# A change to a kernel

A Trainium2 kernel in Tile. Each change is traced through the code before it is run; then its result is given, and at the end why.

## The inputs

From the reference program:

~~~python
D_MODEL = 1024
BATCH = 1
SEQ = 512
DEPTH = 1
HEAD_DIM = 64
DIFF_HEADS = 4
DIFF_QK = 2 * HEAD_DIM
DIFF_V = 2 * HEAD_DIM
DIFF_WIDTH = DIFF_HEADS * DIFF_V
SWA_Q_HEADS = 8
SWA_KV_HEADS = 2
SWA_GROUP = SWA_Q_HEADS // SWA_KV_HEADS
SWA_WIDTH = SWA_Q_HEADS * HEAD_DIM
WINDOW = 128
BLOCK = 128
MIX_WIDTH = DIFF_WIDTH + SWA_WIDTH
N_ATT_HEADS = SWA_Q_HEADS + DIFF_HEADS
COL_DQ = DIFF_HEADS * DIFF_QK
COL_DK = DIFF_HEADS * DIFF_QK
COL_DV = DIFF_HEADS * DIFF_V
COL_SQ = SWA_Q_HEADS * HEAD_DIM
COL_SK = SWA_KV_HEADS * HEAD_DIM
COL_SV = SWA_KV_HEADS * HEAD_DIM
IN_WIDTH = COL_DQ + COL_DK + COL_DV + COL_SQ + COL_SK + COL_SV
SPLITS = (COL_DQ, COL_DQ + COL_DK, COL_DQ + COL_DK + COL_DV, COL_DQ + COL_DK + COL_DV + COL_SQ, COL_DQ + COL_DK + COL_DV + COL_SQ + COL_SK)
PEER_HEADS = 8
N_KEYS = 128
N_EXPERTS = N_KEYS * N_KEYS
PEER_QUERY = 256
PEER_HALF = PEER_QUERY // 2
PEER_TOPK = 16
PEER_CHUNK = 128
LN_EPS = 1e-5
DEEPNORM_ALPHA = (2 * DEPTH) ** 0.25
def setup_inputs(seed: int = 0) -> dict:
    key = jax.random.key(seed)
    ks = jax.random.split(key, 20)
    f32 = jnp.float32
    def nrm(k, shape, s):
        return jax.random.normal(k, shape, f32) * s
    col = jnp.arange(IN_WIDTH)
    is_v = ((col >= SPLITS[1]) & (col < SPLITS[2])) | (col >= SPLITS[4])
    col_scale = jnp.where(is_v, DEEPNORM_BETA, 1.0).astype(f32)
    L, D = DEPTH, D_MODEL
    return {
        "x": nrm(ks[0], (BATCH, SEQ, D), 1.0),
        "c": nrm(ks[1], (BATCH, D), 1.0),
        "w_ada": nrm(ks[2], (L, D, 6 * D), D ** -0.5),
        "b_ada": nrm(ks[3], (L, 6 * D), 0.01),
        "w_in": nrm(ks[4], (L, D, IN_WIDTH), D ** -0.5) * col_scale,
        "lambda_q1": nrm(ks[5], (L, HEAD_DIM), 0.1),
        "lambda_k1": nrm(ks[6], (L, HEAD_DIM), 0.1),
        "lambda_q2": nrm(ks[7], (L, HEAD_DIM), 0.1),
        "lambda_k2": nrm(ks[8], (L, HEAD_DIM), 0.1),
        "subln_g": 1.0 + nrm(ks[9], (L, DIFF_V), 0.02),
        "sinks": nrm(ks[10], (L, SWA_Q_HEADS), 0.5),
        "w_out": nrm(ks[11], (L, MIX_WIDTH, D), MIX_WIDTH ** -0.5 * DEEPNORM_BETA),
        "ln1_g": 1.0 + nrm(ks[12], (L, D), 0.02),
        "ln1_b": nrm(ks[13], (L, D), 0.02),
        "w_pq": nrm(ks[14], (L, D, PEER_HEADS * PEER_QUERY), D ** -0.5),
        "sub_keys": nrm(ks[15], (L, PEER_HEADS, 2, N_KEYS, PEER_HALF), PEER_HALF ** -0.5),
        "u_tab": nrm(ks[16], (L, N_EXPERTS, D), D ** -0.5 * DEEPNORM_BETA),
        "v_tab": nrm(ks[17], (L, N_EXPERTS, D), DEEPNORM_BETA),
        "ln2_g": 1.0 + nrm(ks[18], (L, D), 0.02),
        "ln2_b": nrm(ks[19], (L, D), 0.02),
    }
def setup_inputs(seed=0):
    import zlib
    import numpy as np
    out = dict(_drawn_inputs(seed))
    spreads = {}
    factors = {'b_ada': 4.283,
     'lambda_q1': 8.0,
     'lambda_k1': 3.389,
     'lambda_q2': 4.881,
     'lambda_k2': 6.329,
     'subln_g': 7.271,
     'sinks': 5.878,
     'ln2_g': 2.909,
     'ln2_b': 2.842}
    for name, (base, spread) in spreads.items():
        noise = np.random.default_rng([zlib.crc32(name.encode()), seed]).standard_normal(out[name].shape)
        drawn = base * np.exp(spread * noise) if base else spread * noise
        out[name] = __import__('jax').numpy.asarray(drawn.astype(out[name].dtype))
    for name, factor in factors.items():
        out[name] = (out[name] * factor).astype(out[name].dtype)
    return out
~~~

## The kernel

This version passes the check below.

~~~python
import math
from contextlib import ExitStack
import numpy as np
import concourse.bass as bass
import concourse.tile as tile
from concourse import mybir
from concourse.masks import make_identity
from concourse._compat import with_exitstack
F32 = mybir.dt.float32
F32R = mybir.dt.float32r
BF = mybir.dt.bfloat16
I32 = mybir.dt.int32
U32 = mybir.dt.uint32
AF = mybir.ActivationFunctionType
OP = mybir.AluOpType
AX = mybir.AxisListType
P = 128
D = 1024
S = 512
NT = S // P
KB = D // P
H = 8
K16 = 16
NKEY = 128
DT = NT - 1
TD = DT * P
TG = 16
NTG = TD // TG
EPS = 1e-5
ALPHA = 2.0 ** 0.25
LAM0 = 0.8 - 0.6 * math.exp(-0.0)
LOWEST = -3.0e38
NB = 32
GB = 8
@with_exitstack
def layer(ctx: ExitStack, tc: tile.TileContext, A, out, dbg=None):
    nc = tc.nc
    dma = nc.sync.dma_start
    dbg = dbg or {}
    const = ctx.enter_context(tc.tile_pool(name="const", bufs=1))
    stream = ctx.enter_context(tc.tile_pool(name="stream", bufs=1))
    hpool = ctx.enter_context(tc.tile_pool(name="hpool", bufs=1))
    dram = ctx.enter_context(tc.tile_pool(name="dram", bufs=1, space=bass.MemoryType.DRAM))
    ident = const.tile([P, P], F32, name="ident")
    make_identity(nc, ident)
    iota = const.tile([P, P], F32, name="iota")
    dma(iota, A["iota"].partition_broadcast(P))
    mhalf = const.tile([P, 1], F32, name="mhalf")
    nc.vector.memset(mhalf, -0.5)
    modc = const.tile([P, 48], F32, name="modc")
    bada = const.tile([P, 48], F32, name="bada")
    dma(bada, A["b_ada"])
    x1_d = [dram.tile([P, D], F32, name=f"x1_d{t}") for t in range(NT)]
    h2_d = dram.tile([P, D], F32, name="h2_d")
    g2_d = dram.tile([1, D], F32, name="g2_d")
    a_d = [dram.tile([P, TD], F32, name=f"a_d{e}") for e in range(NB)]
    g_d = dram.tile([NTG, P, NKEY, TG], F32, name="g_d")
    def split(src, shape, eng_hi=None):
        hi = stream.tile(shape, F32R, name="hi", tag="hi", bufs=3)
        lo = stream.tile(shape, F32R, name="lo", tag="lo", bufs=3)
        nc.scalar.copy(hi, src)
        split.last = nc.vector.tensor_sub(lo, src, hi.bitcast(F32))
        return hi, lo
    def load_raw(src, shape):
        raw = stream.tile(shape, F32, name="raw", tag="raw", bufs=3)
        dma(raw, src)
        return raw
    def mm3(ps, lh, ll, rh, rl, first, last):
        nc.tensor.matmul(ps, lh, rh, start=first, stop=False)
        nc.tensor.matmul(ps, lh, rl, start=False, stop=False)
        nc.tensor.matmul(ps, ll, rh, start=False, stop=last)
    def rsqrt_eps(pool, src, n, scale=1.0):
        v = pool.tile([P, n], F32, name="rs_v", tag="rs_v", bufs=4)
        nc.vector.tensor_scalar(v, src, scale, EPS, op0=OP.mult, op1=OP.add)
        r = pool.tile([P, n], F32, name="rs_r", tag="rs_r", bufs=4)
        nc.gpsimd.tensor_tensor(r, v, mhalf.to_broadcast([P, n]), op=OP.pow)
        return r
    def normalize(pool, pre):
        st = pool.tile([P, 2, 6], F32, name="ln_st", tag="ln_st", bufs=2)
        for i in range(2):
            nc.vector.bn_stats(st[:, i, :], pre[:, i * 512:(i + 1) * 512])
        mv = pool.tile([P, 2], F32, name="ln_mv", tag="ln_mv", bufs=2)
        nc.vector.bn_aggr(mv, st)
        r = rsqrt_eps(pool, mv[:, 1:2], 1)
        nc.vector.tensor_scalar(pre, pre, mv[:, 0:1], r, op0=OP.subtract, op1=OP.mult)
    hh = hpool.tile([P, KB, S], F32R, name="hh", tag="hh")
    hl = hpool.tile([P, KB, S], F32R, name="hl", tag="hl")
    pro = ExitStack()
    psA = pro.enter_context(tc.tile_pool(name="psA", bufs=8, space=bass.MemoryType.PSUM))
    def bank(shape=None):
        t = psA.tile([P, 512], F32, name="bank", tag="bank", bufs=8)
        return t
    def row_of(pool, cols, name):
        row = pool.tile([P, D], F32, name=name, tag=name)
        for g in range(2):
            ps = bank()
            for i in range(4):
                k = g * 4 + i
                nc.tensor.matmul(ps[:, i * P:(i + 1) * P], cols[:, k:k + 1].to_broadcast([P, P]), ident,
                                 start=True, stop=True)
            nc.scalar.copy(row[:, g * 512:(g + 1) * 512], ps)
        return row
    at_stack = ExitStack()
    mixp = at_stack.enter_context(tc.tile_pool(name="mixp", bufs=1, reuse_waits="tile"))
    mh = mixp.tile([P, KB, S], F32R, name="mh")
    ml = mixp.tile([P, KB, S], F32R, name="ml")
    gp_stack = ExitStack()
    at = gp_stack.enter_context(tc.tile_pool(name="at", bufs=1, reuse_waits="tile"))
    pg = gp_stack.enter_context(tc.tile_pool(name="pg", bufs=1, reuse_waits="tile"))
    csil = pg.tile([P, D], F32, name="csil")
    dma(csil, A["c"].partition_broadcast(P))
    nc.scalar.activation(csil, csil, AF.Silu)
    scale1 = const.tile([P, KB], F32, name="scale1")
    scale2 = const.tile([P, KB], F32, name="scale2")
    def gemv(which, b):
        n = which * KB + b
        c1 = slice(n, n + 1)
        w = pg.tile([P, D], F32, name="wada", tag="wada", bufs=3)
        dma(w, A["w_adaT"][n])
        junk = pg.tile([P, D], F32, name="junk", tag="junk", bufs=1)
        nc.vector.scalar_tensor_tensor(junk, w, 1.0, csil, op0=OP.mult, op1=OP.mult, accum_out=modc[:, c1])
        if which in (1, 4):
            sc = scale1 if which == 1 else scale2
            nc.vector.tensor_scalar(sc[:, b:b + 1], modc[:, c1], bada[:, c1], 1.0, op0=OP.add, op1=OP.add)
        else:
            nc.vector.tensor_add(modc[:, c1], modc[:, c1], bada[:, c1])
    def rest_mod():
        for w in (2, 4, 3, 5):
            for b in range(KB):
                gemv(w, b)
                yield
    def cols(which):
        return modc[:, which * KB:(which + 1) * KB]
    def drain(g, n=None):
        i = 0
        while n is None or i < n:
            try:
                next(g)
            except StopIteration:
                return False
            i += 1
        return True
    rest = rest_mod()
    dvn = at.tile([P, NT, 640], F32, name="dvn")
    def proj_T(src, pool, name, tag, bufs):
        hi, lo = split(load_raw(src, [P, KB, P]), [P, KB, P])
        ps = bank()
        for k in range(KB):
            mm3(ps, hi[:, k, :], lo[:, k, :], hh[:, k, :], hl[:, k, :], k == 0, k == KB - 1)
            if k % 2:
                yield
        t = pool.tile([P, S], F32, name=name, tag=tag, bufs=bufs)
        nc.scalar.copy(t, ps)
        return t
    pe_order = ExitStack()
    pe_order.enter_context(tc.manual_schedule(engines={mybir.EngineType.PE}))
    pv = [bank() for _ in range(NT)]
    pt4 = [bank() for _ in range(4)]
    for c in range(4):
        for j in range(2):
            k = 2 * c + j
            gemv(1, k)
            gemv(0, k)
            xt = pg.tile([P, S], F32, name="xt", tag="xt", bufs=2)
            dma(xt, A["xT"][:, k, :])
            if j == 0:
                dv_hl = split(load_raw(A["w_dv"][c], [P, 2, 512]), [P, 2, 512])
                t4_hl = split(load_raw(A["w_k4"][c], [P, 2, 512]), [P, 2, 512])
            nc.vector.tensor_scalar(xt, xt, scale1[:, k:k + 1], modc[:, k:k + 1], op0=OP.mult, op1=OP.add)
            nc.scalar.copy(hh[:, k, :], xt)
            nc.vector.tensor_sub(hl[:, k, :], xt, hh[:, k, :].bitcast(F32))
            for t in range(NT):
                ts_ = slice(t * P, (t + 1) * P)
                mm3(pv[t], hh[:, k, ts_], hl[:, k, ts_], dv_hl[0][:, j, :], dv_hl[1][:, j, :], k == 0, k == KB - 1)
            for t in range(4):
                ts_ = slice(t * P, (t + 1) * P)
                mm3(pt4[t], t4_hl[0][:, j, ts_], t4_hl[1][:, j, ts_], hh[:, k, :], hl[:, k, :], k == 0, k == KB - 1)
    qk4 = []
    for t in range(4):
        q = at.tile([P, S], F32, name="qk", tag="qk", bufs=6)
        nc.scalar.copy(q, pt4[t])
        qk4.append(q)
    for t in range(NT):
        nc.scalar.copy(dvn[:, t, 0:512], pv[t])
    subg = at.tile([P, P], F32, name="subg")
    dma(subg, A["subln_g"].partition_broadcast(P))
    nc.vector.tensor_scalar_mul(subg, subg, 1.0 - LAM0)
    sink = at.tile([P, 8], F32, name="sink")
    dma(sink, A["sinks"].partition_broadcast(P))
    lv = at.tile([P, 4, 64], F32, name="lv")
    dma(lv, A["lam"].partition_broadcast(P))
    lj = at.tile([P, 64], F32, name="lj")
    ls = at.tile([P, 2], F32, name="ls")
    for i in range(2):
        nc.vector.scalar_tensor_tensor(lj, lv[:, 2 * i, :], 1.0, lv[:, 2 * i + 1, :], op0=OP.mult, op1=OP.mult,
                                       accum_out=ls[:, i:i + 1])
    nc.scalar.activation(ls, ls, AF.Exp)
    nlam = at.tile([P, 1], F32, name="nlam")
    nc.vector.scalar_tensor_tensor(nlam, ls[:, 1:2], -LAM0, ls[:, 0:1], op0=OP.add, op1=OP.subtract)
    def to_mix_T(k, m):
        ps = bank()
        for t in range(NT):
            nc.tensor.transpose(ps[:, t * P:(t + 1) * P], m[:, t, :], ident)
        nc.scalar.copy(mh[:, k, :], ps)
        nc.vector.tensor_sub(ml[:, k, :], ps, mh[:, k, :].bitcast(F32))
    def small(name, shape):
        return at.tile(shape, F32, name=name, tag=name, bufs=3)
    def diff_a(h, dq, dk):
        bias = at.tile([P, S], F32, name="dbias", tag="dbias", bufs=2)
        dma(bias, A["dbias"][h])
        mx, nmx, z, rz = (small(n, [P, 8]) for n in ("mx", "nmx", "z", "rz"))
        cc = small("cc", [P, NT])
        av = at.tile([P, 10, P], F32, name="a", tag="a", bufs=2)
        for qb in (3, 2, 1, 0):
            nk = (qb + 1) * P
            sm = []
            hs = slice(2 * qb, 2 * qb + 2)
            for m in range(2):
                j = 2 * qb + m
                rows = slice(64 * m, 64 * m + 64)
                ps = bank()
                nc.tensor.matmul(ps[:, :nk], dq[rows, qb * P:nk], dk[rows, :nk], start=True, stop=True)
                s = at.tile([P, S], F32, name="s", tag="s", bufs=4)
                nc.vector.tensor_tensor_reduce(s[:, :nk], ps[:, :nk], bias[:, (3 - qb) * P:], op0=OP.add, op1=OP.max,
                                               scale=0.125, scalar=LOWEST, accum_out=mx[:, j:j + 1])
                sm.append(s)
            fill()
            nc.vector.tensor_scalar_mul(nmx[:, hs], mx[:, hs], -1.0)
            for m in range(2):
                j = 2 * qb + m
                nc.scalar.activation(sm[m][:, :nk], sm[m][:, :nk], AF.Exp, bias=nmx[:, j:j + 1],
                                     accum_out=z[:, j:j + 1])
            nc.vector.reciprocal(rz[:, hs], z[:, hs])
            nc.vector.scalar_tensor_tensor(cc[:, qb:qb + 1], z[:, 2 * qb:2 * qb + 1], rz[:, 2 * qb + 1:2 * qb + 2],
                                           nlam, op0=OP.mult, op1=OP.mult)
            o0 = qb * (qb + 1) // 2
            a = av[:, o0:o0 + qb + 1, :].rearrange("p k c -> p (k c)")
            nc.vector.scalar_tensor_tensor(a, sm[1][:, :nk], cc[:, qb:qb + 1], sm[0][:, :nk],
                                           op0=OP.mult, op1=OP.add)
        return av, rz
    def diff_av(h, po, qb, aT):
        for kb in range(qb + 1):
            nc.tensor.matmul(po[:, qb * P:(qb + 1) * P], aT[:, kb * P:(kb + 1) * P],
                             dvn[:, kb, h * P:(h + 1) * P], start=(kb == 0), stop=(kb == qb))
    def diff_b(h, st):
        av, rz = st
        pend = None
        ss = small("ss", [P, NT])
        o = at.tile([P, NT, P], F32, name="o", tag="o", bufs=2)
        po = bank()
        for qb in (3, 2, 1, 0):
            nk = (qb + 1) * P
            o0 = qb * (qb + 1) // 2
            pt = bank()
            for kb in range(qb + 1):
                nc.tensor.transpose(pt[:, kb * P:(kb + 1) * P], av[:, o0 + kb, :], ident)
            aT = at.tile([P, S], F32, name="aT", tag="aT", bufs=3)
            nc.scalar.copy(aT[:, :nk], pt[:, :nk])
            fill()
            if pend:
                diff_av(h, po, *pend)
            pend = (qb, aT)
        fill()
        diff_av(h, po, *pend)
        for qb in range(NT):
            oj = at.tile([P, P], F32, name="oj", tag="oj", bufs=1)
            nc.scalar.activation(o[:, qb, :], po[:, qb * P:(qb + 1) * P], AF.Copy, scale=rz[:, 2 * qb:2 * qb + 1])
            nc.scalar.activation(oj, o[:, qb, :], AF.Square, accum_out=ss[:, qb:qb + 1])
        r = rsqrt_eps(at, ss, NT, 1.0 / P)
        for qb in range(NT):
            nc.vector.scalar_tensor_tensor(o[:, qb, :], o[:, qb, :], r[:, qb:qb + 1], subg, op0=OP.mult, op1=OP.mult)
        return h, o
    def swa_a(j, sq, sk):
        bias = at.tile([P, 2, 256], F32, name="wbias", tag="wbias", bufs=2)
        for g in range(2):
            dma(bias[:, g, :], A["wbias"][j + 4 * g])
        mx, nmx, z, rz, es = (small(n, [P, NT, 2]) for n in ("mx", "nmx", "z", "rz", "es"))
        sk2 = sink[:, j:j + 5:4]
        av = at.tile([P, NT, 2, 256], F32, name="a", tag="a", bufs=2)
        for qb in range(NT):
            k0 = max(qb - 1, 0)
            nk = (qb + 1 - k0) * P
            s = av[:, qb]
            ps = bank()
            for g in range(2):
                rows = slice(64 * g, 64 * g + 64)
                pg_ = ps[:, g * 256:g * 256 + nk]
                nc.tensor.matmul(pg_, sq[rows, qb * P:(qb + 1) * P], sk[rows, k0 * P:(qb + 1) * P],
                                 start=True, stop=True)
                nc.vector.tensor_tensor_reduce(s[:, g, :nk], pg_, bias[:, g, 256 - nk:], op0=OP.add, op1=OP.max,
                                               scale=0.125, scalar=LOWEST, accum_out=mx[:, qb, g:g + 1])
            if qb % 2:
                fill()
            nc.vector.tensor_max(mx[:, qb, :], mx[:, qb, :], sk2)
            nc.vector.tensor_scalar_mul(nmx[:, qb, :], mx[:, qb, :], -1.0)
            for g in range(2):
                nc.scalar.activation(s[:, g, :nk], s[:, g, :nk], AF.Exp, bias=nmx[:, qb, g:g + 1],
                                     accum_out=z[:, qb, g:g + 1])
        nc.vector.tensor_add(es, nmx, sk2[:, None, :].to_broadcast([P, NT, 2]))
        nc.scalar.activation(es, es, AF.Exp)
        nc.vector.tensor_add(z, z, es)
        nc.vector.reciprocal(rz, z)
        return av, rz
    def swa_av(po, qb, aT):
        k0 = max(qb - 1, 0)
        nkb = qb + 1 - k0
        for g in range(2):
            for kb in range(nkb):
                c0 = qb * P + 64 * g
                nc.tensor.matmul(po[:, c0:c0 + 64], aT[:, g, kb * P:(kb + 1) * P],
                                 dvn[:, k0 + kb, 512 + 64 * g:576 + 64 * g], start=(kb == 0), stop=(kb == nkb - 1))
    def swa_b(j, st):
        av, rz = st
        pend = None
        o = at.tile([P, NT, P], F32, name="o", tag="o", bufs=2)
        po = bank()
        for qb in range(NT):
            k0 = max(qb - 1, 0)
            nkb = qb + 1 - k0
            nk = nkb * P
            pt = bank()
            for g in range(2):
                for kb in range(nkb):
                    nc.tensor.transpose(pt[:, g * 256 + kb * P:g * 256 + (kb + 1) * P],
                                        av[:, qb, g, kb * P:(kb + 1) * P], ident)
            aT = at.tile([P, 2, 256], F32, name="waT", tag="aT", bufs=3)
            nc.scalar.copy(aT[:, :, :nk], pt.rearrange("p (g c) -> p g c", g=2)[:, :, :nk])
            fill()
            if pend:
                swa_av(po, *pend)
            pend = (qb, aT)
        fill()
        swa_av(po, *pend)
        nc.vector.tensor_tensor(o.rearrange("p t (g e) -> p t g e", g=2),
                                po.rearrange("p (t g e) -> p t g e", t=NT, g=2),
                                rz[:, :, :, None].to_broadcast([P, NT, 2, 64]), op=OP.mult)
        return 4 + j, o
    proj = {0: (qk4[0], qk4[1]), 1: (qk4[2], qk4[3])}
    wo = []
    pw = {}
    def out_mm(t, ks):
        ts_ = slice(t * P, (t + 1) * P)
        if t not in pw:
            pw[t] = [bank() for _ in range(2)]
        for k in ks:
            for f in range(2):
                fs = slice(f * 512, (f + 1) * 512)
                mm3(pw[t][f], mh[:, k, ts_], ml[:, k, ts_], wo[k][0][:, fs], wo[k][1][:, fs], k == 0, k == KB - 1)
            yield
    def qk(b):
        return proj_T(A["w_inT"][b], at, "qk", "qk", 6)
    def filler():
        for u in (2, 3):
            q = yield from qk(u)
            k = yield from qk(4 + u)
            proj[u] = (q, k)
        svT = yield from proj_T(A["w_inT"][13], pg, "svT", "svT", 1)
        sk = yield from proj_T(A["w_inT"][12], at, "skp", "skp", 1)
        ps = bank()
        for t in range(NT):
            nc.tensor.transpose(ps[:, t * P:(t + 1) * P], svT[:, t * P:(t + 1) * P], ident)
        nc.scalar.copy(dvn[:, :, 512:640], ps.rearrange("p (t c) -> p t c", t=NT))
        for j in range(4):
            q = yield from qk(8 + j)
            proj[4 + j] = (q, sk)
    flow = filler()
    quota = [0.0, 0.0]
    def fill():
        quota[0] += quota[1]
        while quota[0] >= 1.0:
            quota[0] -= 1.0
            if not drain(flow, 1):
                return
    stage_a, stage_b = {}, {}
    per = (5, 5, 7, 10, 5, 4, 4, 0, 0, 0)
    for u in range(10):
        while u < 8 and u not in proj:
            drain(flow, 1)
        quota[1] = per[u] / (4.0 if u == 0 else 8.0)
        if u < 8:
            stage_a[u] = diff_a(u, *proj.pop(u)) if u < 4 else swa_a(u - 4, *proj.pop(u))
        if 0 <= u - 1 < 8:
            v = u - 1
            stage_b[v] = diff_b(v, stage_a.pop(v)) if v < 4 else swa_b(v - 4, stage_a.pop(v))
        if 0 <= u - 2:
            to_mix_T(*stage_b.pop(u - 2))
        if u > 0:
            drain(rest, 5)
    drain(flow)
    drain(rest)
    gp_stack.close()
    lt = at_stack.enter_context(tc.tile_pool(name="lt", bufs=1, reuse_waits="tile"))
    for k in range(KB):
        raw = load_raw(A["w_out"][k], [P, D])
        hi = lt.tile([P, D], F32R, name=f"wo_h{k}")
        lo = lt.tile([P, D], F32R, name=f"wo_l{k}")
        nc.scalar.copy(hi, raw)
        nc.vector.tensor_sub(lo, raw, hi.bitcast(F32))
        wo.append((hi, lo))
    ln1g = lt.tile([P, D], F32, name="ln1g")
    dma(ln1g, A["ln1_g"].partition_broadcast(P))
    ln1b = lt.tile([P, D], F32, name="ln1b")
    dma(ln1b, A["ln1_b"].partition_broadcast(P))
    lnc = lt.tile([P, 2, KB], F32, name="lnc")
    dma(lnc, A["ln1_c"])
    hs_c = lt.tile([P, 2, KB], F32, name="hs_c")
    nc.vector.tensor_mul(hs_c[:, 0], lnc[:, 0], scale2)
    nc.vector.tensor_mul(hs_c[:, 1], lnc[:, 1], scale2)
    nc.vector.tensor_add(hs_c[:, 1], hs_c[:, 1], cols(3))
    g1row = row_of(lt, cols(2), "g1row")
    h2h = hpool.tile([P, KB, S], F32R, name="h2h", tag="hh")
    h2l = hpool.tile([P, KB, S], F32R, name="h2l", tag="hl")
    def post_ln(t):
        pre = lt.tile([P, D], F32, name="pre", tag="pre", bufs=2)
        xt = lt.tile([P, D], F32, name="xin", tag="xin", bufs=2)
        dma(xt, A["x"][t])
        for i in range(2):
            s = slice(i * 512, (i + 1) * 512)
            nc.vector.tensor_mul(pre[:, s], pw[t][i], g1row[:, s])
        nc.vector.scalar_tensor_tensor(pre, xt, ALPHA, pre, op0=OP.mult, op1=OP.add)
        normalize(lt, pre)
        return pre, xt
    def post_T(t, pre):
        for g in range(2):
            ps = bank()
            for j in range(4):
                k = 4 * g + j
                nc.tensor.transpose(ps[:, j * P:(j + 1) * P], pre[:, k * P:(k + 1) * P], ident)
            hT = lt.tile([P, 4, P], F32, name="hT", tag="hT", bufs=2)
            for j in range(4):
                k = 4 * g + j
                nc.scalar.activation(hT[:, j, :], ps[:, j * P:(j + 1) * P], AF.Identity,
                                     bias=hs_c[:, 1, k:k + 1], scale=hs_c[:, 0, k:k + 1])
            d = (slice(None), slice(4 * g, 4 * g + 4), slice(t * P, (t + 1) * P))
            nc.scalar.copy(h2h[d], hT)
            nc.vector.tensor_sub(h2l[d], hT, h2h[d].bitcast(F32))
    def post_x(t, pre, x1):
        nc.vector.tensor_mul(x1, pre, ln1g)
        nc.vector.tensor_add(x1, x1, ln1b)
        dma(x1_d[t], x1)
        if "x1" in dbg:
            dma(dbg["x1"][t * P:(t + 1) * P, :], x1)
        if t == 0:
            sc2row = row_of(lt, scale2, "rowtmp")
            h2 = pre
            nc.vector.tensor_mul(h2, x1, sc2row)
            sh2row = row_of(lt, cols(3), "rowtmp")
            nc.vector.tensor_add(h2, h2, sh2row)
            dma(h2_d, h2)
            g2row = row_of(lt, cols(5), "rowtmp")
            dma(g2_d, g2row[0:1, :])
    ln = {}
    drain(out_mm(0, range(KB)))
    ln[0] = post_ln(0)
    drain(out_mm(1, range(KB)))
    post_T(0, ln[0][0])
    ln[1] = post_ln(1)
    post_x(0, *ln[0])
    drain(out_mm(2, range(KB)))
    post_T(1, ln[1][0])
    post_x(1, *ln[1])
    ln[2] = post_ln(2)
    drain(out_mm(3, range(KB)))
    post_T(2, ln[2][0])
    ln[3] = post_ln(3)
    post_T(3, ln[3][0])
    pe_order.close()
    post_x(2, *ln[2])
    post_x(3, *ln[3])
    at_stack.close()
    sel = ctx.enter_context(tc.tile_pool(name="sel", bufs=1, reuse_waits="tile"))
    vals = sel.tile([P, NT, 16, K16], F32, name="vals")
    idxs = sel.tile([P, NT, 16, K16], U32, name="idxs")
    lev = sel.tile([P, K16, K16], BF, name="lev")
    nc.vector.tensor_copy(lev, iota[:, 0:K16, None].to_broadcast([P, K16, K16]))
    def top16(src, v, ix):
        nc.vector.max(v[:, 0:8], src)
        nc.vector.max_index(ix[:, 0:8], v[:, 0:8], src)
        nc.vector.match_replace(src, v[:, 0:8], src, LOWEST)
        nc.vector.max(v[:, 8:16], src)
        nc.vector.max_index(ix[:, 8:16], v[:, 8:16], src)
    q_stack = ExitStack()
    pq = q_stack.enter_context(tc.tile_pool(name="pq", bufs=1, reuse_waits="tile"))
    skT = pq.tile([P, 16, NKEY], F32, name="skT")
    dma(skT, A["skT"])
    def scores(b, qT):
        ps = bank()
        for t in range(NT):
            nc.tensor.matmul(ps[:, t * P:(t + 1) * P], qT[:, t * P:(t + 1) * P], skT[:, b, :], start=True, stop=True)
        so = pq.tile([P, NT, NKEY], F32, name="so", tag="so", bufs=4)
        nc.scalar.copy(so.rearrange("p t n -> p (t n)"), ps)
        for t in (1, 2, 3, 0):
            top16(so[:, t, :], vals[:, t, b, :], idxs[:, t, b, :])
    prev = None
    for b in range(16):
        raw = load_raw(A["w_pqT"][b], [P, KB, P])
        hi, lo = split(raw, [P, KB, P])
        ps = bank()
        for k in range(KB):
            mm3(ps, hi[:, k, :], lo[:, k, :], h2h[:, k, :], h2l[:, k, :], k == 0, k == KB - 1)
        qT = pq.tile([P, S], F32, name="qT", tag="qT", bufs=3)
        nc.scalar.copy(qT, ps)
        if prev:
            scores(*prev)
        prev = (b, qT)
    scores(*prev)
    q_stack.close()
    pro.close()
    psB = ctx.enter_context(tc.tile_pool(name="psB", bufs=1, space=bass.MemoryType.PSUM, reuse_waits="tile"))
    ring = ctx.enter_context(tc.tile_pool(name="ring", bufs=1, reuse_waits="tile"))
    gath = ctx.enter_context(tc.tile_pool(name="gath", bufs=1, reuse_waits="tile"))
    acts = {}
    def accbank():
        return psB.tile([P, 512], F32, name="acc", tag="acc", bufs=6)
    def topk(t, pool):
        v4 = vals[:, t].rearrange("p (h two) k -> p h two k", two=2)
        ixb = sel.tile([P, H, 2, K16], BF, name="ixb", tag="ixb", bufs=1)
        nc.vector.tensor_copy(ixb, idxs[:, t].rearrange("p (h two) k -> p h two k", two=2))
        cand = sel.tile([P, H, 80], F32, name="cand", tag="cand", bufs=1)
        nc.vector.tensor_tensor(cand[:, :, 0:16], v4[:, :, 0, 0:1].to_broadcast([P, H, 16]), v4[:, :, 1, :], op=OP.add)
        nc.vector.tensor_tensor(cand[:, :, 16:72].rearrange("p h (a b) -> p h a b", b=8),
                                v4[:, :, 0, 1:8, None].to_broadcast([P, H, 7, 8]),
                                v4[:, :, 1, None, 0:8].to_broadcast([P, H, 7, 8]), op=OP.add)
        nc.vector.tensor_tensor(cand[:, :, 72:80], v4[:, :, 0, 8:16], v4[:, :, 1, 0:1].to_broadcast([P, H, 8]),
                                op=OP.add)
        yield 1.1
        tv = sel.tile([P, H, K16], F32, name="tv", tag="tv", bufs=1)
        tp = sel.tile([P, H, K16], U32, name="tp", tag="tp", bufs=1)
        for h in range(H):
            top16(cand[:, h, :], tv[:, h, :], tp[:, h, :])
            yield 0.75
        pf = sel.tile([P, H, K16], F32, name="pf", tag="pf", bufs=1)
        pu = sel.tile([P, H, K16], U32, name="pu", tag="pu", bufs=1)
        ex = sel.tile([P, H, K16], F32, name="ex", tag="ex", bufs=1)
        qf = sel.tile([P, H, K16], F32, name="qf", tag="qf", bufs=1)
        ab = sel.tile([P, 2, H, K16], BF, name="ab", tag="ab", bufs=1)
        nc.vector.tensor_copy(pf, tp)
        nc.vector.tensor_scalar(pu, pf, 8.0, 8.0, op0=OP.max, op1=OP.subtract)
        nc.vector.tensor_scalar(pu, pu, 3, None, op0=OP.logical_shift_right)
        nc.vector.tensor_copy(qf, pu)
        nc.vector.tensor_scalar(ex, pf, 72.0, 0.0, op0=OP.subtract, op1=OP.max)
        nc.vector.tensor_add(ab[:, 0], qf, ex)
        nc.vector.scalar_tensor_tensor(ex, qf, 8.0, ex, op0=OP.mult, op1=OP.add)
        nc.vector.tensor_scalar(qf, pf, 16.0, 8.0, op0=OP.is_ge, op1=OP.mult)
        nc.vector.tensor_sub(pf, pf, qf)
        nc.vector.tensor_sub(ab[:, 1], pf, ex)
        yield 1.8
        i01 = sel.tile([P, 2, H, K16], F32, name="i01", tag="i01", bufs=1)
        for s in range(2):
            ixx = pool.tile([P, H, K16, K16], BF, name="ixx", tag="ixx", bufs=1)
            nc.scalar.copy(ixx, ixb[:, :, s, :, None].to_broadcast([P, H, K16, K16]))
            eq = pool.tile([P, H, K16, K16], BF, name="eq", tag="eq", bufs=1)
            nc.vector.tensor_tensor(eq, ab[:, s, :, None, :].to_broadcast([P, H, K16, K16]),
                                    lev[:, None].to_broadcast([P, H, K16, K16]), op=OP.is_equal)
            yield 1.1
            nc.vector.tensor_mul(eq, eq, ixx)
            yield 1.1
            for w in (8, 4, 2):
                nc.vector.tensor_add(eq[:, :, 0:w, :], eq[:, :, 0:w, :], eq[:, :, w:2 * w, :])
            nc.vector.tensor_add(i01[:, s], eq[:, :, 0, :], eq[:, :, 1, :])
            yield 1.4
        g = sel.tile([P, H, K16], F32, name="g", tag="g", bufs=1)
        nc.vector.tensor_sub(g, tv, tv[:, :, 0:1].to_broadcast([P, H, K16]))
        nc.scalar.activation(g, g, AF.Exp)
        zg = sel.tile([P, H], F32, name="zg", tag="zg", bufs=1)
        nc.vector.tensor_reduce(zg, g, axis=AX.X, op=OP.add)
        nc.vector.reciprocal(zg, zg)
        nc.vector.tensor_mul(g, g, zg[:, :, None].to_broadcast([P, H, K16]))
        yield 1.0
        return i01, g
    def make_g(t, pool):
        i01, g = yield from topk(t, pool)
        ps = accbank()
        nc.tensor.transpose(ps[:, 0:P], i01[:, 0].rearrange("p h k -> p (h k)"), ident)
        nc.tensor.transpose(ps[:, P:2 * P], i01[:, 1].rearrange("p h k -> p (h k)"), ident)
        nc.tensor.transpose(ps[:, 2 * P:3 * P], g.rearrange("p h k -> p (h k)"), ident)
        iT = pool.tile([P, 3, P], F32, name="iT", tag="iT", bufs=1)
        nc.scalar.copy(iT.rearrange("p a t -> p (a t)"), ps[:, :3 * P])
        for tg in range(P // TG):
            stage = pool.tile([P, NKEY, TG], F32, name="stage", tag="stage", bufs=2)
            for q in range(TG // 8):
                t0 = tg * TG + q * 8
                oh0 = pool.tile([P, 8, P], F32, name="oh0", tag="oh0", bufs=1)
                nc.vector.tensor_tensor(oh0, iT[:, 0, t0:t0 + 8, None].to_broadcast([P, 8, P]),
                                        iota[:, None, :].to_broadcast([P, 8, P]), op=OP.is_equal)
                oh1 = pool.tile([P, 8, P], F32, name="oh1", tag="oh1", bufs=2)
                nc.vector.tensor_tensor(oh1, iT[:, 1, t0:t0 + 8, None].to_broadcast([P, 8, P]),
                                        iota[:, None, :].to_broadcast([P, 8, P]), op=OP.is_equal)
                go = pool.tile([P, 8, P], F32, name="go", tag="go", bufs=2)
                for i in range(8):
                    nc.scalar.activation(go[:, i, :], oh0[:, i, :], AF.Copy, scale=iT[:, 2, t0 + i:t0 + i + 1])
                for u in range(2):
                    ps = accbank()
                    for i in range(4):
                        nc.tensor.matmul(ps[:, i * P:(i + 1) * P], oh1[:, 4 * u + i, :], go[:, 4 * u + i, :],
                                         start=True, stop=True)
                    w = q * 8 + u * 4
                    nc.scalar.copy(stage[:, :, w:w + 4].rearrange("p i t -> p t i"),
                                   ps.rearrange("p (t i) -> p t i", t=4))
                yield 2.4
            dma(g_d[(t - 1) * (P // TG) + tg], stage)
    def all_g(pool):
        for t in range(1, NT):
            yield from make_g(t, pool)
    acc0 = gath.tile([P, D], F32, name="acc0")
    h2n = gath.tile([P, D], F32, name="h2n")
    dma(h2n, h2_d)
    def gather_tile(pool):
        i01, g = yield from topk(0, pool)
        ef = gath.tile([P, P], F32, name="ef")
        nc.vector.scalar_tensor_tensor(ef, i01[:, 0].rearrange("p h k -> p (h k)"), float(NKEY),
                                       i01[:, 1].rearrange("p h k -> p (h k)"), op0=OP.mult, op1=OP.add)
        ei = gath.tile([P, P], I32, name="ei")
        nc.vector.tensor_copy(ei, ef)
        w0 = gath.tile([P, P], F32, name="w0")
        nc.vector.tensor_copy(w0, g.rearrange("p h k -> p (h k)"))
        dots = gath.tile([P, P], F32, name="dots")
        yield 0.6
        def fetch(tab, j):
            b = gath.tile([P, D], F32, name="gb", tag="gb", bufs=4)
            nc.gpsimd.indirect_dma_start(out=b, out_offset=None, in_=A[tab],
                                         in_offset=bass.IndirectOffsetOnAxis(ap=ei[:, j:j + 1], axis=0))
            return b
        for j in range(P):
            b = fetch("u_tab", j)
            paced(nc.vector.scalar_tensor_tensor(b, b, 1.0, h2n, op0=OP.mult, op1=OP.mult,
                                                 accum_out=dots[:, j:j + 1]))
            yield 1.25
        nc.scalar.activation(dots, dots, AF.Gelu)
        nc.vector.tensor_mul(w0, w0, dots)
        for j in range(P):
            b = fetch("v_tab", j)
            if j == 0:
                paced(nc.vector.tensor_scalar_mul(acc0, b, w0[:, 0:1]))
            else:
                paced(nc.vector.scalar_tensor_tensor(acc0, b, w0[:, j:j + 1], acc0, op0=OP.mult, op1=OP.add))
            yield 1.2
    pace = []
    def paced(ins):
        if len(pace) > 1:
            tc.add_manual_dep(ins.ins, pace[-2].ins.name,
                              mybir.DependencyInfo(mybir.DependencyClass.NoSync, mybir.DependencyReason.DATA),
                              reason="spread over the blocks")
    def pull(gen, us):
        while us > 0:
            try:
                us -= next(gen)
            except StopIteration:
                return us
        return us
    def u_block(e):
        raw = load_raw(A["u_T"][e], [P, KB, P])
        hi, lo = split(raw, [P, KB, P])
        ps = psB.tile([P, TD], F32, name="st", tag="st", bufs=2)
        for k in range(KB):
            mm3(ps, hi[:, k, :], lo[:, k, :], h2h[:, k, P:], h2l[:, k, P:], k == 0, k == KB - 1)
        pace.append(split.last)
        a = ring.tile([P, TD], F32, name="a_r", tag="a_r", bufs=NB + 1)
        nc.scalar.activation(a, ps, AF.Gelu)
        acts[e] = a
    def keep(e):
        if NB <= e < 2 * NB:
            dma(a_d[e - NB], acts[e])
            acts[e] = None
    g_stack = ExitStack()
    gp = g_stack.enter_context(tc.tile_pool(name="gp", bufs=1, reuse_waits="tile"))
    gt = gather_tile(gp)
    gg = all_g(gp)
    c1 = c2 = 0.0
    for e in range(2 * NB):
        u_block(e)
        keep(e)
        if e < 8:
            drain(gt, 3 if e < 6 else 1)
            continue
        c1 = pull(gg, c1 + 3.4)
        c2 = pull(gt, c2 + 1.0)
    pull(gg, 1e9)
    g_stack.close()
    v_stack = ExitStack()
    vp = v_stack.enter_context(tc.tile_pool(name="vp", bufs=1, reuse_waits="tile"))
    pacc = [[accbank() for _ in range(2)] for _ in range(DT)]
    order = list(range(NB)) + list(range(2 * NB, NKEY)) + list(range(NB, 2 * NB))
    def g_load(e):
        gl = vp.tile([P, NTG, GB * TG], F32, name="gl", tag="gl", bufs=2)
        dma(gl, g_d.rearrange("g p i t -> p g (i t)")[:, :, e * TG:(e + GB) * TG])
        return gl
    def v_block(n):
        e = order[n]
        raw = load_raw(A["v_blk"][e], [P, D])
        hi, lo = split(raw, [P, D])
        a = acts.pop(e)
        if a is None:
            a = vp.tile([P, TD], F32, name="a_b", tag="a_b", bufs=2)
            dma(a, a_d[e - NB])
        w = vp.tile([P, TD], F32, name="w", tag="w", bufs=2)
        i = e % GB
        nc.vector.tensor_mul(w.rearrange("p (g t) -> p g t", t=TG), a.rearrange("p (g t) -> p g t", t=TG),
                             gl[:, :, i * TG:(i + 1) * TG])
        wh = vp.tile([P, TD], F32R, name="wh", tag="wh", bufs=3)
        wl = vp.tile([P, TD], F32R, name="wl", tag="wl", bufs=3)
        nc.scalar.copy(wh, w)
        pace.append(nc.vector.tensor_sub(wl, w, wh.bitcast(F32)))
        return n, hi, lo, wh, wl
    def v_mm(t, n, hi, lo, wh, wl):
        ts_ = slice(t * P, (t + 1) * P)
        for f in range(2):
            fs = slice(f * 512, (f + 1) * 512)
            mm3(pacc[t][f], wh[:, ts_], wl[:, ts_], hi[:, fs], lo[:, fs], n == 0, n == NKEY - 1)
    c2 = 0.0
    last = []
    LAST = 3
    for n in range(NKEY):
        if order[n] % GB == 0:
            gl = g_load(order[n])
        if n + 2 * NB < NKEY:
            u_block(n + 2 * NB)
            c2 = pull(gt, c2 + 3.2)
        else:
            c2 = pull(gt, c2 + 0.8)
        if n == NKEY - 12:
            pull(gt, 1e9)
            fa = hpool.tile([P, 4, D], F32, name="fa", tag="hh")
            fb = hpool.tile([P, 4, D], F32, name="fb", tag="hl")
            g2r, ln2g, ln2b = (fa[:, i, :] for i in range(3))
            dma(g2r, g2_d[0].partition_broadcast(P))
            dma(ln2g, A["ln2_g"].partition_broadcast(P))
            dma(ln2b, A["ln2_b"].partition_broadcast(P))
            xr = [fa[:, 3, :]] + [fb[:, i, :] for i in range(3)]
            for t in range(NT):
                dma(xr[t], x1_d[t])
            pre = [h2n] + [gath.tile([P, D], F32, name="gb", tag="gb", bufs=4) for _ in range(DT)]
            def finish(t, src):
                for f in range(2):
                    fs = slice(f * 512, (f + 1) * 512)
                    nc.vector.tensor_mul(pre[t][:, fs], src[f], g2r[:, fs])
                nc.vector.scalar_tensor_tensor(pre[t], xr[t], ALPHA, pre[t], op0=OP.mult, op1=OP.add)
                normalize(vp, pre[t])
                nc.vector.tensor_mul(pre[t], pre[t], ln2g)
                nc.vector.tensor_add(pre[t], pre[t], ln2b)
                dma(out[t], pre[t])
            finish(0, (acc0[:, 0:512], acc0[:, 512:1024]))
        blk = v_block(n)
        if n < NKEY - LAST:
            for t in range(DT):
                v_mm(t, *blk)
        else:
            last.append(blk)
    for t in range(DT):
        for blk in last:
            v_mm(t, *blk)
        finish(t + 1, pacc[t])
    v_stack.close()
def layout(inp):
    c = np.ascontiguousarray
    x = np.asarray(inp["x"])[0]
    w_in = np.asarray(inp["w_in"])[0]
    arr = {}
    arr["x"] = c(x.reshape(NT, P, D))
    arr["xT"] = c(x.T.reshape(KB, P, S).transpose(1, 0, 2))
    arr["c"] = c(np.asarray(inp["c"])[0])
    arr["w_adaT"] = c(np.asarray(inp["w_ada"])[0].T.reshape(48, P, D))
    arr["b_ada"] = c(np.asarray(inp["b_ada"])[0].reshape(48, P).T)
    def kblk(w):
        n = w.shape[1] // P
        return c(w.reshape(KB, P, n, P).transpose(2, 1, 0, 3))
    qk = [w_in[:, 0:1024]]
    sq = w_in[:, 1536:2048].reshape(D, 2, 4, 64)
    qk.append(sq.transpose(0, 2, 1, 3).reshape(D, 512))
    qk.append(w_in[:, 2048:2304])
    arr["w_inT"] = kblk(np.concatenate(qk, axis=1))
    arr["w_dv"] = c(w_in[:, 1024:1536].reshape(4, 2, P, 512).transpose(0, 2, 1, 3))
    k4 = np.concatenate([qk[0][:, o:o + P] for o in (0, 512, P, 512 + P)], axis=1)
    arr["w_k4"] = c(k4.reshape(4, 2, P, 512).transpose(0, 2, 1, 3))
    arr["lam"] = c(np.concatenate([np.asarray(inp[k])[0] for k in ("lambda_q1", "lambda_k1", "lambda_q2", "lambda_k2")]).reshape(4, 64))
    arr["subln_g"] = c(np.asarray(inp["subln_g"])[0])
    arr["sinks"] = c(np.asarray(inp["sinks"])[0])
    w_out = np.asarray(inp["w_out"])[0]
    swa = w_out[512:].reshape(2, 4, 64, D).transpose(1, 0, 2, 3).reshape(512, D)
    arr["w_out"] = c(np.concatenate([w_out[:512], swa]).reshape(KB, P, D))
    arr["ln1_c"] = c(np.stack([np.asarray(inp[k])[0].reshape(KB, P).T for k in ("ln1_g", "ln1_b")], axis=1))
    for k in ("ln1_g", "ln1_b", "ln2_g", "ln2_b"):
        arr[k] = c(np.asarray(inp[k])[0])
    arr["w_pqT"] = kblk(np.asarray(inp["w_pq"])[0])
    arr["skT"] = c(np.asarray(inp["sub_keys"])[0].reshape(16, NKEY, P).transpose(2, 0, 1))
    u = np.asarray(inp["u_tab"])[0]
    v = np.asarray(inp["v_tab"])[0]
    arr["u_tab"] = c(u)
    arr["v_tab"] = c(v)
    arr["u_T"] = c(u.reshape(NKEY, P, KB, P).transpose(0, 3, 2, 1))
    arr["v_blk"] = c(v.reshape(NKEY, P, D))
    arr["iota"] = np.arange(P, dtype=np.float32)
    slopes = np.exp2((-8.0 * np.arange(1, 13) / 12).astype(np.float32)).astype(np.float32)
    i = np.arange(P)[:, None]
    dist = (384 + i - np.arange(S)[None, :]).astype(np.float32)
    arr["dbias"] = np.stack([np.where(dist >= 0, -s * dist, np.float32(-1e30)) * np.float32(8) for s in slopes[8:]]).astype(np.float32)
    dist = (P + i - np.arange(2 * P)[None, :]).astype(np.float32)
    ok = (dist >= 0) & (dist < 128)
    arr["wbias"] = np.stack([np.where(ok, -s * dist, np.float32(-1e30)) * np.float32(8) for s in slopes[:8]]).astype(np.float32)
    return arr
def build(arrays, dbg_shapes=None):
    import concourse.bacc as _bacc
    nc = _bacc.Bacc("TRN2", target_bir_lowering=False, num_devices=1)
    A = {n: nc.dram_tensor(n, a.shape, mybir.dt.from_np(a.dtype), kind="ExternalInput").ap()
         for n, a in arrays.items()}
    out = nc.dram_tensor("out", (NT, P, D), F32, kind="ExternalOutput").ap()
    dbg = {n: nc.dram_tensor(n, s, F32, kind="ExternalOutput").ap() for n, s in (dbg_shapes or {}).items()}
    with tile.TileContext(nc) as tc:
        layer(tc, A, out, dbg)
    return nc
def kernel(**inputs):
    from concourse.bass_utils import run_bass_kernel_spmd as _run
    arrays = layout(inputs)
    nc = build(arrays)
    r = _run(nc, [arrays], core_ids=[0])
    return r.results[0]["out"].reshape(1, S, D)
~~~

## The check

Each version is built for the chip and then run in the instruction-level simulator with its race detector on. The run must end, and the outputs must be finite and agree with the reference within bounds. A version can fail by a data race, a semaphore race, a deadlock, NaN or inf, wrong values, a read of memory that it has not written, or a refusal by the build. The simulator fills memory that was never written with NaN and refuses most reads of bytes that still belong to an earlier tile. Tile gives a tile its slot at its first write; tiles of one tag take their slots in the order in which the code first writes them, while other ready work may be reordered; a deadlock over slots is found when the kernel is built. The race detector takes semaphore waits and drains, with what follows from them, as order. Queue order serves between TensorE's matmuls and transposes, except in the row-tile case below; on another engine it does not order a compute instruction's write after an earlier compute instruction's read, whatever the distance. It also counts as data races, when nothing orders them, two engines on one PSUM bank and 32-partition quadrant, reads included; two matmuls from different row tiles of one tiling mode into one bank and quadrant; and two Pool instructions in which different Q7 cores both read or both write the same 16 partitions, the cores being counted from each operand's start partition. A wait on an engine's compute instruction covers its earlier compute instructions. Most reads of SBUF or PSUM bytes last written under another tensor's name are refused, padding included.

## Change 1, to the kernel above

~~~diff
--- before.py
+++ after.py
@@ -55,6 +55,12 @@
     g2_d = dram.tile([1, D], F32, name="g2_d")
     a_d = [dram.tile([P, TD], F32, name=f"a_d{e}") for e in range(NB)]
     g_d = dram.tile([NTG, P, NKEY, TG], F32, name="g_d")
+    pace = [None]
+    def paced(ins):
+        if pace[0] is not None:
+            tc.add_manual_dep(ins.ins, pace[0].ins.name,
+                              mybir.DependencyInfo(mybir.DependencyClass.NoSync, mybir.DependencyReason.DATA),
+                              reason="spread over the blocks")
     def split(src, shape, eng_hi=None):
         hi = stream.tile(shape, F32R, name="hi", tag="hi", bufs=3)
         lo = stream.tile(shape, F32R, name="lo", tag="lo", bufs=3)
@@ -118,7 +124,7 @@
         w = pg.tile([P, D], F32, name="wada", tag="wada", bufs=3)
         dma(w, A["w_adaT"][n])
         junk = pg.tile([P, D], F32, name="junk", tag="junk", bufs=1)
-        nc.vector.scalar_tensor_tensor(junk, w, 1.0, csil, op0=OP.mult, op1=OP.mult, accum_out=modc[:, c1])
+        paced(nc.vector.scalar_tensor_tensor(junk, w, 1.0, csil, op0=OP.mult, op1=OP.mult, accum_out=modc[:, c1]))
         if which in (1, 4):
             sc = scale1 if which == 1 else scale2
             nc.vector.tensor_scalar(sc[:, b:b + 1], modc[:, c1], bada[:, c1], 1.0, op0=OP.add, op1=OP.add)
@@ -221,7 +227,7 @@
                 ps = bank()
                 nc.tensor.matmul(ps[:, :nk], dq[rows, qb * P:nk], dk[rows, :nk], start=True, stop=True)
                 s = at.tile([P, S], F32, name="s", tag="s", bufs=4)
-                nc.vector.tensor_tensor_reduce(s[:, :nk], ps[:, :nk], bias[:, (3 - qb) * P:], op0=OP.add, op1=OP.max,
+                pace[0] = nc.vector.tensor_tensor_reduce(s[:, :nk], ps[:, :nk], bias[:, (3 - qb) * P:], op0=OP.add, op1=OP.max,
                                                scale=0.125, scalar=LOWEST, accum_out=mx[:, j:j + 1])
                 sm.append(s)
             fill()
@@ -287,7 +293,9 @@
                 pg_ = ps[:, g * 256:g * 256 + nk]
                 nc.tensor.matmul(pg_, sq[rows, qb * P:(qb + 1) * P], sk[rows, k0 * P:(qb + 1) * P],
                                  start=True, stop=True)
-                nc.vector.tensor_tensor_reduce(s[:, g, :nk], pg_, bias[:, g, 256 - nk:], op0=OP.add, op1=OP.max,
+            for g in range(2):
+                pg_ = ps[:, g * 256:g * 256 + nk]
+                pace[0] = nc.vector.tensor_tensor_reduce(s[:, g, :nk], pg_, bias[:, g, 256 - nk:], op0=OP.add, op1=OP.max,
                                                scale=0.125, scalar=LOWEST, accum_out=mx[:, qb, g:g + 1])
             if qb % 2:
                 fill()
@@ -384,8 +392,7 @@
             stage_b[v] = diff_b(v, stage_a.pop(v)) if v < 4 else swa_b(v - 4, stage_a.pop(v))
         if 0 <= u - 2:
             to_mix_T(*stage_b.pop(u - 2))
-        if u > 0:
-            drain(rest, 5)
+        drain(rest, 4)
     drain(flow)
     drain(rest)
     gp_stack.close()
@@ -510,6 +517,7 @@
     ring = ctx.enter_context(tc.tile_pool(name="ring", bufs=1, reuse_waits="tile"))
     gath = ctx.enter_context(tc.tile_pool(name="gath", bufs=1, reuse_waits="tile"))
     acts = {}
+    pace_next = [pace[0]]
     def accbank():
         return psB.tile([P, 512], F32, name="acc", tag="acc", bufs=6)
     def topk(t, pool):
@@ -635,12 +643,6 @@
             else:
                 paced(nc.vector.scalar_tensor_tensor(acc0, b, w0[:, j:j + 1], acc0, op0=OP.mult, op1=OP.add))
             yield 1.2
-    pace = []
-    def paced(ins):
-        if len(pace) > 1:
-            tc.add_manual_dep(ins.ins, pace[-2].ins.name,
-                              mybir.DependencyInfo(mybir.DependencyClass.NoSync, mybir.DependencyReason.DATA),
-                              reason="spread over the blocks")
     def pull(gen, us):
         while us > 0:
             try:
@@ -654,7 +656,7 @@
         ps = psB.tile([P, TD], F32, name="st", tag="st", bufs=2)
         for k in range(KB):
             mm3(ps, hi[:, k, :], lo[:, k, :], h2h[:, k, P:], h2l[:, k, P:], k == 0, k == KB - 1)
-        pace.append(split.last)
+        pace[0], pace_next[0] = pace_next[0], split.last
         a = ring.tile([P, TD], F32, name="a_r", tag="a_r", bufs=NB + 1)
         nc.scalar.activation(a, ps, AF.Gelu)
         acts[e] = a
@@ -700,7 +702,7 @@
         wh = vp.tile([P, TD], F32R, name="wh", tag="wh", bufs=3)
         wl = vp.tile([P, TD], F32R, name="wl", tag="wl", bufs=3)
         nc.scalar.copy(wh, w)
-        pace.append(nc.vector.tensor_sub(wl, w, wh.bitcast(F32)))
+        pace[0], pace_next[0] = pace_next[0], nc.vector.tensor_sub(wl, w, wh.bitcast(F32))
         return n, hi, lo, wh, wl
     def v_mm(t, n, hi, lo, wh, wl):
         ts_ = slice(t * P, (t + 1) * P)
~~~

### Trace

1. The hunks, in order.
- H1 moves `pace` and `paced` to the top. `pace` becomes a one-entry list, and the NoSync edge points at `pace[0]`.
- H2 wraps the VectorE product in `gemv` (`junk`, `w`, `csil`, `modc`) in `paced`.
- H3 stores each score reduce of `diff_a` in `pace[0]`. Operands are unchanged.
- H4 splits the `g` loop of `swa_a`: both score matmuls into `ps` (tag `bank`) are issued first, then both reduces, which are stored in `pace[0]`.
- H5 replaces `drain(rest, 5)` for u > 0 by `drain(rest, 4)` for every u.
- H6 adds `pace_next = [pace[0]]`.
- H7 removes the old `pace` and `paced`.
- H8 and H9 replace the appends in `u_block` and `v_block` by a two-entry shift.

2. H4, the two matmuls by hand. `ps = bank()` gives one `[128, 512]` fp32 tile, which is 2048 bytes per partition, one bank.
- qb = 0: k0 = 0, nk = 128. g = 0 writes `ps[:, 0:128]` from `sq[0:64, 0:128]` and `sk[0:64, 0:128]`. g = 1 writes `ps[:, 256:384]` from `sq[64:128, 0:128]` and `sk[64:128, 0:128]`.
- qb = 1: k0 = 0, nk = 256. The outputs are columns 0:256 and 256:512.
- qb = 3: k0 = 2, nk = 256. The same columns, with keys 256:512.

The stationary operand has 128 columns, so both outputs cover partitions 0 to 127, all four quadrants of that bank.

3. Which part of the array does each matmul use? Both contract over 64 partitions: `rows = slice(64 * g, 64 * g + 64)`. The Trainium skill, "TensorE: Matmul & The Clock Gate", states that the row position of a tile follows the start partition of the operands and that matmuls on distinct row groups run concurrently. So g = 0 sits on the row tile at 0 and g = 1 on the row tile at 64. Both have the same tile shape, 64 rows by 128 columns.

4. What ordered the two matmuls in the old code? The sequence was matmul g = 0, reduce g = 0 reading `pg_`, matmul g = 1, reduce g = 1. The reduce on VectorE waits by semaphore for matmul 0. Matmul 1 writes the bank that VectorE has just read, and Tile serializes a same-bank pair on two engines, so matmul 1 waits for reduce 0. That chain puts matmul 1 after the completion of matmul 0, through semaphores alone.

5. What orders them in the new code? The sequence is matmul 0, matmul 1, reduce 0, reduce 1. The VectorE read that stood between the two writes is gone, and both waits of step 4 go with it. Matmul 1 writes columns disjoint from matmul 0, and Tile gives two TensorE instructions queue order only. The inputs of matmul 1 are `sq` and `sk`, written by `nc.scalar.copy(t, ps)` in `proj_T` before either matmul, so a wait on them says nothing about matmul 0. `fill()` comes after both loops, so no other TensorE work or drain lies between the pair. `manual_schedule` on PE keeps them adjacent in the queue.

The check does not accept queue order across row tiles, and it counts two matmuls from different row tiles of one tiling mode into one bank and quadrant as a data race. The Trainium skill, "PSUM — Partial Sum Buffer", states that different row tiles may not access one bank at the same time and that software must synchronize them. The pair is therefore unordered. It first appears at u = 4, `swa_a(0)`, qb = 0, and recurs 16 times, on every schedule.

6. Does the same hazard exist in `diff_a` (H3)? There `ps = bank()` stands inside `for m in range(2)`, so each row tile gets a tile of its own, and two live tiles never share a bank. The assignment to `pace[0]` emits no instruction.

7. H4, values and readers. Both matmuls have `start=True, stop=True`. The second clears the written-bits of the bank but not the data, and nothing accumulates afterwards, so columns 0:nk survive. `pg_` is recomputed in the second loop with the same slice, so each reduce reads only written columns. Reduce 0 must now wait for matmul 1 as a same-bank access, which Tile's tracker supplies.

8. H2, can the new edges close a cycle? During the prologue `pace[0]` is `None`, so `gemv(1, k)` and `gemv(0, k)` for k = 0 to 7 get no edge. From u = 0 on, each product gets an edge to the last reduce traced before it, which at u = 0 is qb = 0, m = 1 of `diff_a(0)`. The edge points backwards in trace order on the same engine.

Does that reduce need anything a later `gemv` produces or releases? The `gemv` calls hold `wada` (3 slots) and `junk` (1 slot), which attention never uses. They write `modc` columns 16 to 47 and `scale2`, while attention depends only on `scale1` and columns 0 to 7 through `hh` and `hl`. A `wada` load takes a slot released by an earlier-traced `gemv`, whose own edge points further back. Every wait runs backwards in trace order, so no cycle is formed.

9. H5, the count. `rest_mod` yields 4 × 8 = 32 times. Four per trip gives 4 after u = 0, 20 after u = 4 and 32 after u = 7. At u = 8 `next` raises `StopIteration` and `drain` returns False. All 32 calls precede `gp_stack.close()`, which releases `pg`. The first readers, `hs_c` from `scale2` and `cols(3)`, and `row_of(lt, cols(2), "g1row")`, come after that close.

10. H6 to H9, the shift. Before the expert phase, `pace[0]` and `pace_next[0]` both hold the last reduce of `swa_a(3)`. After `u_block(0)`, `pace[0]` is still that reduce and `pace_next[0]` is the subtraction of block 0. After `u_block(1)`, `pace[0]` is the subtraction of block 0, equal to the old `pace[-2]`, and this holds on all later trips.

The first `paced` call in `gather_tile` follows 1 + 8 + 1 + 6 + 1 + 1 = 18 yields. The first six blocks drain 6 × 3 = 18, so the first call falls at e = 6 with an edge to block 5, as before. In H9 the right-hand side is evaluated first, so `tensor_sub` is traced once and the old `pace_next[0]` moves down. `paced` reads the outer `pace`, which is only mutated and never rebound.

11. Space and legality. No tile, tag or `bufs` value changes, and no operand moves to another engine or memory. A new use of the builder is an edge naming the result of `tensor_tensor_reduce`. How that return value is formed is not printed, and the forecast does not rest on it.

12. Weighing. The pacing edges point backwards, the `gemv` count is complete, and the shift reproduces the old list. One fault remains and is certain on every schedule: in `swa_a`, two matmuls from the row tiles at 0 and 64 write one PSUM bank on all four quadrants with only queue order between them, because the intervening reduce was moved out. Nothing traced earlier fails, and the values themselves would agree. The forecast is a data race, reported at the first sliding-window block.

Verdict before the run: it fails with a data race (chance of passing: 5 in 100).

### Result

The version failed with a data race.

~~~text
PsumBankConflict: PSUM bank conflict (core 0): PE WRITE(bank_1309) and the earlier PE WRITE(bank_1309) both use PSUM bank 0, partitions 0-31, and nothing orders them: the earlier instruction is PE instruction #471 and engine PE is only synchronized with PE instructions through #457. PSUM collision: two Tensor Engine matmuls from different row tiles (stationary operands at SBUF partitions 0 and 64, tiling mode 64x128) write the same PSUM bank quadrant (partitions 0-127 and 0-127) without ordering. The PE array runs different row tiles of one tiling mode concurrently; on trn2 this is NRT error 1004 (PSUM_COLLISION) at 4 or more fp32 columns per matmul and silently wrong sums at 1-2 columns.
Prior Instruction I-1310 :  PE Matmult wait:S[Activation_49]>=105 out=[dt.float32@bank_1309_set:[[512, 128], [1, 128]]] in=[dt.float32@skp_1180_set:[[512, 64], [1, 128]], dt.float32@qk_1237_set:[[512, 64], [1, 128]]] start_tensor_calc=True stop_tensor_calc=True tile_size=(64, 128) tile_position=(0, 0) 
Current Instruction I-1311 :  PE Matmult out=[dt.float32@bank_1309_set+256:[[512, 128], [1, 128]]] in=[dt.float32@skp_1180_set+32768:[[512, 64], [1, 128]], dt.float32@qk_1237_set+32768:[[512, 64], [1, 128]]] start_tensor_calc=True stop_tensor_calc=True tile_size=(64, 128) tile_position=(64, 0)  update:S[PE_49]+=2
~~~

## Trying a fix

Step 5 found it: PE instructions I-1310 and I-1311 are the g = 0 and g = 1 score matmuls of `swa_a`, from `tile_position` (0, 0) and (64, 0), both into `bank_1309`, with PE synchronized only through #457. Each row tile needs its own bank, which keeps the two loops.

~~~diff
--- before.py
+++ after.py
@@ -288,12 +288,12 @@
             nk = (qb + 1 - k0) * P
             s = av[:, qb]
-            ps = bank()
+            ps = [bank() for _ in range(2)]
             for g in range(2):
                 rows = slice(64 * g, 64 * g + 64)
-                pg_ = ps[:, g * 256:g * 256 + nk]
+                pg_ = ps[g][:, :nk]
                 nc.tensor.matmul(pg_, sq[rows, qb * P:(qb + 1) * P], sk[rows, k0 * P:(qb + 1) * P],
                                  start=True, stop=True)
             for g in range(2):
-                pg_ = ps[:, g * 256:g * 256 + nk]
+                pg_ = ps[g][:, :nk]
                 pace[0] = nc.vector.tensor_tensor_reduce(s[:, g, :nk], pg_, bias[:, g, 256 - nk:], op0=OP.add, op1=OP.max,
                                                scale=0.125, scalar=LOWEST, accum_out=mx[:, qb, g:g + 1])
~~~

Two live tiles never share a bank, so the two row tiles no longer meet, and reuse of a slot waits for the reduce that read it. Each reduce reads exactly the `nk` columns its matmul wrote. `swa_a` now takes two of the eight `bank` slots per `qb`, as `diff_a` does, and its readers are traced before `fill()`, so no slot deadlock is expected. A fault hidden in the later phases is the remaining, small risk. Chance of passing: 92 in 100.

The patched version passed the check.

The run confirms that a `bank` tile for each `g` clears the conflict, that the slots suffice, and that the check finds no second fault; the patched version was not run on a chip. The patch cures the fault: the two matmuls stay back to back and write different banks. It gives up one more of the eight `bank` slots per `qb`. Putting the reduce back inside the first `g` loop would also serve, but would undo that hunk.

## Why change 1 failed

The deciding rule is the check's, and the Trainium skill, "PSUM — Partial Sum Buffer", states it too: different row tiles of one tiling mode must not write one bank and quadrant unordered, even at disjoint columns. Before the change, the reduce for g = 0 stood between the two writes: it waited for the first matmul, and the second waited for it. A chip would be harmed: the same page reports error 1004 at 4 or more fp32 columns, and these matmuls write 128 or 256.

The trace in hindsight. The forecast was right. Step 5 decided it, on steps 2 to 4.

Step 5, "both waits of step 4 go with it", is false: only matmul 1's wait on reduce 0 goes, and reduce 0 still waits for TensorE. Step 5, "recurs 16 times": there are 4 × 4 = 16 pairs in all, so 15 after the first. That the reported pair is the one of `swa_a(0)` is likely; the message does not name j. Step 12, "the values themselves would agree", was not run.

Step 11 left the unprinted return value of `tensor_tensor_reduce` open. The patched version keeps those edges and passes, so the build accepts them, and steps 8 to 10 met no deadlock or race in the simulator.

To carry over. When an edit groups matmuls together and moves a PSUM reader out from between them, compare their operands' start partitions and their output banks and quadrants. Matmuls from different row tiles of one tiling mode need different banks or quadrants, which separate PSUM tiles give, or an order by a semaphore chain or a drain, since queue order and disjoint columns do not separate them.
